# A change to a kernel

A Trainium2 kernel in Tile. Each change is traced through the code before it is run; then its result is given, and at the end why.

## The inputs

From the reference program:

~~~python
D_MODEL = 1024
BATCH = 1
SEQ = 512
DEPTH = 1
GRID_W = 64
CTX_LEN = 256
N_Q_HEADS = 8
N_KV_HEADS = 2
HEAD_DIM = 64
GROUP = N_Q_HEADS // N_KV_HEADS
ATTN_DIM = N_Q_HEADS * HEAD_DIM
KV_DIM = N_KV_HEADS * HEAD_DIM
CONV_DIM = D_MODEL - ATTN_DIM
MIX_DIM = ATTN_DIM + CONV_DIM
CONV_K = 3
OFF_K = ATTN_DIM
OFF_V = OFF_K + KV_DIM
OFF_B = OFF_V + KV_DIM
OFF_C = OFF_B + CONV_DIM
OFF_U = OFF_C + CONV_DIM
MIX_IN_DIM = OFF_U + CONV_DIM
D_FF = 2816
N_MOD = 9
ROPE_THETA = 10000.0
Q_BLOCK = 128
ATTN_SCALE = HEAD_DIM ** -0.5
EPS = 1e-6
D_MIX = D_MODEL
RET_HEADS = 4
RET_WIDTH = D_MIX // 2
RET_DK = RET_WIDTH // RET_HEADS
RET_DV = RET_WIDTH // RET_HEADS
GLA_HEADS = 4
GLA_WIDTH = D_MIX - RET_WIDTH
GLA_DV = GLA_WIDTH // GLA_HEADS
GLA_DK = GLA_DV // 2
GLA_RANK = 16
GLA_GATE_NORM = 16.0
CHUNK = 64
ROPE_BASE = 10000.0
N_KEYS = 128
N_EXPERTS = N_KEYS * N_KEYS
PEER_HEADS = 8
PEER_TOPK = 16
PEER_DQ = 256
PEER_BLOCK = 128
N_MOD_2 = 6
IN_COLS = sum(IN_SIZES)
def setup_inputs(seed=0):
    out = dict(first_inputs(seed))
    for name, value in second_inputs(seed + 1).items():
        if name != "x":
            out[name + "_2"] = value
    return out
def setup_inputs(seed=0):
    import zlib
    import numpy as np
    out = dict(_drawn_inputs(seed))
    spreads = {}
    factors = {'norm_ffn1': 4.836,
     'q_norm': 8.0,
     'k_norm': 8.0,
     'attn_out_norm': 3.888,
     'conv_out_norm': 3.896,
     'norm_ffn2': 5.283,
     'norm1_w_2': 5.11,
     'norm2_w_2': 4.561,
     'gla_gk_bias_f_2': 7.121,
     'gla_gk_bias_b_2': 7.716,
     'norm_f_w_2': 2.837}
    for name, (base, spread) in spreads.items():
        noise = np.random.default_rng([zlib.crc32(name.encode()), seed]).standard_normal(out[name].shape)
        drawn = base * np.exp(spread * noise) if base else spread * noise
        out[name] = __import__('jax').numpy.asarray(drawn.astype(out[name].dtype))
    for name, factor in factors.items():
        out[name] = (out[name] * factor).astype(out[name].dtype)
    return out
~~~

## The kernel

This version passes the check below. Parts that the changes do not touch are left out, as marked.

~~~python
from contextlib import ExitStack
import numpy as np
import concourse.bass as bass
import concourse.tile as tile
from concourse import mybir
F32 = mybir.dt.float32
F16 = mybir.dt.float16
U32 = mybir.dt.uint32
I32 = mybir.dt.int32
AF = mybir.ActivationFunctionType
ALU = mybir.AluOpType
AX = mybir.AxisListType.X
MUL, ADD, SUB = ALU.mult, ALU.add, ALU.subtract
P = 128
D = 1024
KT = 8
T = 512
NT = 4
TC = 256
DFF = 2816
NJ = 22
EPS = 1e-6
NEG = -3.0e38
WS = 64.0
AS = 0.125
US = 4.0
GS = 16.0
GPAT = "DPDP"
# ... lines 29 to 48 left out
    def rope(nf):
        inv = (f(10000.0) ** (-np.arange(nf, dtype=f) / f(nf))).astype(f)
        ang = np.concatenate([row[:, None] * inv, col[:, None] * inv], 1).astype(f)
        return [a.reshape(NT, P, 2 * nf).transpose(1, 0, 2).reshape(P, -1).astype(f) for a in (np.cos(ang), np.sin(ang))]
# ... lines 53 to 62 left out
class Rot:
    def __init__(self, items):
        self.items, self.i = items, 0
    def __call__(self):
        r = self.items[self.i % len(self.items)]
        self.i += 1
        return r
def shp(ap, shape):
    if len(shape) == 1:
        return ap
    names = "abcde"[:len(shape)]
    return ap.rearrange(f"p ({' '.join(names)}) -> p {' '.join(names)}", **dict(zip(names, shape)))
class Buf:
    def __init__(self, ap, off, n):
        self.ap, self.off, self.n = ap, off, n
    def f(self, *shape, at=0):
        n = int(np.prod(shape))
        assert at + n <= self.n
        return shp(self.ap[:, at:at + n], shape)
    def h(self, *shape, at=0):
        n = int(np.prod(shape))
        assert at % 2 == 0 and n % 2 == 0 and at + n <= 2 * self.n
        return shp(self.ap[:, at // 2:(at + n) // 2].bitcast(F16), shape)
    def u(self, *shape, at=0):
        n = int(np.prod(shape))
        return shp(self.ap[:, at:at + n].bitcast(U32), shape)
NARENA = 51900
def build(tc, A, cst, coff, out, stop=None, dbg=None):
# ... lines 91 to 93 left out
    sb = es.enter_context(tc.tile_pool(name="sb", bufs=1))
    psp = es.enter_context(tc.tile_pool(name="psp", bufs=1, space=bass.MemoryType.PSUM))
    drp = es.enter_context(tc.tile_pool(name="drp", bufs=1, space=bass.MemoryType.DRAM))
    es.enter_context(tc.manual_schedule())
    es.enter_context(nc.allow_non_contiguous_dma(reason="strided weight tiles"))
    V, S, G, PE, SP = nc.vector, nc.scalar, nc.gpsimd, nc.tensor, nc.sync
    arena = sb.tile([P, NARENA], F32, name="arena")
    holes = [(0, NARENA)]
    def al(n, top=False):
        n = -(-n // 8) * 8
        for i in (range(len(holes) - 1, -1, -1) if top else range(len(holes))):
            o, m = holes[i]
            if m >= n:
                if top:
                    holes[i] = (o, m - n)
                    b = Buf(arena[:, o + m - n:o + m], o + m - n, n)
                else:
                    holes[i] = (o + n, m - n)
                    b = Buf(arena[:, o:o + n], o, n)
                if holes[i][1] == 0:
                    holes.pop(i)
                return b
        raise MemoryError(f"arena: {n} wanted, {holes}")
    def fr(*bs):
        for b in bs:
            holes.append((b.off, b.n))
        holes.sort()
        i = 0
        while i + 1 < len(holes):
            if holes[i][0] + holes[i][1] == holes[i + 1][0]:
                holes[i] = (holes[i][0], holes[i][1] + holes[i + 1][1])
                holes.pop(i + 1)
            else:
                i += 1
    def room(n):
        return any(m >= n for _, m in holes)
    banks = [psp.tile([P, 512], F32, name=f"bank{i}") for i in range(8)]
    def checkpoint(name, ap):
        if dbg is not None and name in dbg:
            n = ap.shape[1:]
            o = dbg[name][:ap.shape[0], :int(np.prod(n))]
            if len(n) > 1:
                o = shp(o, tuple(n))
            G.dma_start(o, ap)
        if stop == name:
            raise Stop
    def mm(o, l, r, start=True, stop=True):
        PE.matmul(o, l, r, start=start, stop=stop)
    def tr(o, i):
        PE.transpose(o, i, (ident if i.dtype == F32 else ident16)[:i.shape[0], :i.shape[0]])
    def mm3(o, ws, xs, first=True, last=True):
        n = len(ws)
        for k in range(n):
            (wh, wl), (xh, xl) = ws[k], xs[k]
            mm(o, wh, xh, first and k == 0, False)
            mm(o, wh, xl, False, False)
            mm(o, wl, xh, False, last and k == n - 1)
    def act(o, i, f=AF.Copy, **kw):
        S.activation(o, i, f, **kw)
    flip = [0]
    def copy(o, i):
        flip[0] ^= 1
        if flip[0]:
            act(o, i)
        else:
            V.tensor_copy(o, i)
    def stt(o, a, s, b, op0, op1):
        V.scalar_tensor_tensor(o, a, s, b, op0=op0, op1=op1)
    def tt(o, a, b, op, e=None):
        (e or V).tensor_tensor(o, a, b, op=op)
    def tsc(o, a, s, op, s2=None, op2=None, e=None):
        if op2 is None:
            (e or V).tensor_scalar(o, a, s, None, op0=op)
        else:
            (e or V).tensor_scalar(o, a, s, s2, op0=op, op1=op2)
    W4 = {k: v[0] for k, v in A.items() if len(v.shape) == 4}
    W = {k: (v[0] if len(v.shape) == 3 and v.shape[0] == 1 else v) for k, v in A.items()}
    def cdma(o, key, eng=None):
        a, n = coff[key]
        (eng or S).dma_start(o, cst[:, a:a + n])
    NSTG, NRAW, NSPL = 2, 2, 5
    stg_free = [al(2048) for _ in range(NSTG)]
    raw_free = [al(2048) for _ in range(NRAW)]
    spl_free = [al(2048) for _ in range(NSPL)]
    q_load, q_raw, q_split = [], [], []
    staged, ready = {}, {}
    def pump_load():
        while q_load and stg_free:
            key, fn = q_load.pop(0)
            staged[key] = stg_free.pop(0)
            fn(staged[key])
            q_split.append(key)
        while q_raw and raw_free:
            key, fn = q_raw.pop(0)
            staged[key] = raw_free.pop(0)
            fn(staged[key])
    info = {}
    def pump_split(n=99):
        pump_load()
        while q_split and spl_free and n > 0:
            key = q_split.pop(0)
            b, s = staged.pop(key), spl_free.pop(0)
            m, sc_ = info[key]
            hi, lo = s.h(m), s.h(m, at=s.n)
            for c in range(0, m, 1024):
                e = min(c + 1024, m)
                act(hi[:, c:e], b.f(m)[:, c:e], scale=sc_)
                stt(lo[:, c:e], b.f(m)[:, c:e], sc_, hi[:, c:e], MUL, SUB)
            ready[key] = s
            stg_free.append(b)
            pump_load()
            n -= 1
    def need(key):
        while key not in ready:
            before = len(ready)
            pump_split(1)
            assert len(ready) > before, (key, q_split[:3], len(spl_free), len(stg_free), list(staged))
        return ready[key]
    def need_raw(key):
        pump_load()
        return staged[key]
    def done_raw(key):
        raw_free.append(staged.pop(key))
        pump_load()
    def done(key):
        spl_free.append(ready.pop(key))
    def ring(lst, n, size=2048):
        while len(lst) > n:
            fr(lst.pop())
        while len(lst) < n:
            lst.append(al(size))
    def wload(key, w, r0, nk, c0, ncol, raw=False, scale=WS):
        src = w[r0:r0 + nk * P, c0:c0 + ncol].rearrange("(k p) c -> p k c", p=P)
        info[key] = (nk * ncol, scale)
        (q_raw if raw else q_load).append((key, lambda b: SP.dma_start(b.f(nk, ncol), src)))
    def wk(b, nk, ncol, c0, n=P):
        h, l = b.h(nk, ncol), b.h(nk, ncol, at=2048)
        return [(h[:, k, c0:c0 + n], l[:, k, c0:c0 + n]) for k in range(nk)]
    small = lambda n: al(n).f(n)
    ident, ones, iota = small(P), small(P), small(P)
    ident16 = al(64).h(P)
    vec, mods, mods2, sc, eps, mcol = small(256), small(144), small(96), small(32), small(8)[:, 0:1], small(64)
    rst = al(768).f(768)
    tmpb = [al(512) for _ in range(3)]
    tmps = [b.f(512) for b in tmpb]
    tmp = Rot(tmps)
    m3 = mods.rearrange("p (n j) -> p n j", j=2)
    m23 = mods2.rearrange("p (n j) -> p n j", j=2)
    mcv = mcol.rearrange("p (a k) -> p a k", k=8)
# ... lines 243 to 245 left out
    vi, r = {}, [0, 0]
    def vrow(t, name, ap, n):
        S.dma_start(rows[t][r[t]:r[t] + n, :], ap)
        vi[name] = 128 * t + r[t]
        r[t] += n
# ... lines 251 to 261 left out
    b_xt, b_ct = al(4096), al(2048)
    xtok, ctok = b_xt.f(NT, D), b_ct.f(2, D)
    SP.dma_start(xtok, A["x"][0].rearrange("(a p) d -> p a d", p=P))
    SP.dma_start(ctok, A["ctx"][0].rearrange("(a p) d -> p a d", p=P))
    vrow(1, "b_mod", r8b(A["b_mod_2"]), 48)
    vrow(1, "final_norm", r8(A["final_norm"]), 8)
    vrow(1, "norm1", r8b(A["norm1_w_2"]), 8)
# ... lines 269 to 280 left out
    cols = lambda name, n: vec[:, vi[name]:vi[name] + n]
    scv = sc.rearrange("p (k j) -> p k j", j=4)
    act(sc.rearrange("p (k j) -> p j k", j=4), vec[:, 0:32].rearrange("p (j k) -> p j k", j=4), AF.Silu)
    for n in range(8):
        wload(("ada", n), W["w_ada"], 0, KT, 256 * n, 256, raw=True)
    rest = [("ada", n) for n in range(8, 36)] + [("mod", n) for n in range(24)]
    moditems = list(rest)
    def put_mod():
        if rest:
            kind, n = rest.pop(0)
            wload((kind, n), W["w_ada"] if kind == "ada" else W["w_mod_2"], 0, KT, 256 * n, 256, raw=True)
    for ch in range(11):
        for g in range(2):
            wload(("f1", ch, g), W["w_ffn1_in"], 0, KT, DFF * g + 256 * ch, 256)
            put_mod()
    for n in range(8):
        for hh in range(2):
            wload(("f1o", n, hh), W["w_ffn1_out"], 11 * P * hh, 11, P * n, P)
            put_mod()
            put_mod()
    b_x, b_c = al(4096), al(2048)
    xT, cT = b_x.f(KT, T), b_c.f(KT, TC)
    pump_load()
    bk = Rot(banks)
    for k in range(KT):
        b = bk()
        for a in range(NT):
            tr(b[:, P * a:P * a + P], xtok[:, a, P * k:P * k + P])
        copy(xT[:, k, :], b)
    for k in range(0, KT, 2):
        b = bk()
        for kk in range(2):
            for a in range(2):
                tr(b[:, 256 * kk + P * a:256 * kk + P * a + P], ctok[:, a, P * (k + kk):P * (k + kk) + P])
        copy(cT[:, k:k + 2, :], b.rearrange("p (a b) -> p a b", a=2))
    fr(b_xt, b_ct)
    checkpoint("xT", b_x.f(4096))
    def mods_pe(key, dst, bias, pair, b, b2):
        w = need_raw(key).f(KT, 256)
        for k in range(KT):
            mm(b[0:2, 0:256], scv[:, k, 2 * pair:2 * pair + 2], w[:, k, :], k == 0, k == KT - 1)
        done_raw(key)
        t = tmp()
        act(t[0:2, 0:256], b[0:2, 0:256])
        n0 = key[1] * 2
        for q in range(2):
            tr(b2[:, 2 * q:2 * q + 2], t[0:2, P * q:P * q + P])
        V.tensor_tensor(dst[:, n0:n0 + 2, :], b2[:, 0:4].rearrange("p (n j) -> p n j", j=2),
                        vec[:, bias + n0:bias + n0 + 2].unsqueeze(2).to_broadcast([P, 2, 2]), op=ADD)
    for n in range(8):
        mods_pe(("ada", n), m3, vi["b_ada"], 0, banks[n % 4], banks[4 + n % 4])
    checkpoint("mods01", mods[:, 0:32])
    macc = Rot([rst[:, 0:256], rst[:, 256:512], rst[:, 512:768]])
    def mods_dve(key, bank):
        kind, n = key
        ada = kind == "ada"
        both = n < 20 if ada else n < 8
        pair = 0 if ada else 1
        w = need_raw(key).f(KT, 256)
        accs = []
        for j in range(2 if both else 1):
            acc = macc()
            cl = lambda k: scv[:, k, 2 * pair + j:2 * pair + j + 1]
            tsc(acc, w[:, 0, :], cl(0), MUL)
            for k in range(1, KT):
                stt(acc, w[:, k, :], cl(k), acc, MUL, ADD)
            accs.append(acc)
        done_raw(key)
        return (key, accs, bank)
    def mods_fin(item):
        (kind, n), accs, bank = item
        dst, bias = (m3, vi["b_ada"]) if kind == "ada" else (m23, vi["b_mod"])
        na = len(accs)
        for j, acc in enumerate(accs):
            for q in range(2):
                tr(bank[:, 256 * j + P * q:256 * j + P * q + P], acc[:, P * q:P * q + P])
        d = dst[:, 2 * n:2 * n + 2, 0:na]
        V.tensor_reduce(d.rearrange("p n j -> p j n"), bank[:, 0:256 * na].rearrange("p (j n c) -> p j n c", j=na, n=2),
                        axis=AX, op=ADD)
        tt(d, d, vec[:, bias + 2 * n:bias + 2 * n + 2].unsqueeze(2).to_broadcast([P, 2, na]), ADD)
    pend = []
    def mhook(i):
        if pend:
            mods_fin(pend.pop(0))
        if moditems and moditems[0] in staged:
            pend.append(mods_dve(moditems.pop(0), banks[6 + (i & 1)]))
    def sumsq(srcs, bank, N):
        acc = tmps[0][:, :N]
        act(acc, srcs[0], AF.Square)
        for i, s_ in enumerate(srcs[1:]):
            q = tmps[1 + i % 2][:, :N]
            act(q, s_, AF.Square)
            tt(acc, acc, q, ADD)
        mm(bank[:, :N], ones, acc)
    def rstd(bank, N, n, o):
        act(o, bank[:, :N], AF.Sqrt, bias=eps, scale=1.0 / n)
        V.reciprocal(o, o)
    def split(src, hi, lo, add=0.0):
        if isinstance(add, float):
            act(hi, src)
            tt(lo, src, hi, SUB)
        else:
            act(hi, src, AF.Identity, bias=add)
            stt(lo, src, add, hi, ADD, SUB)
    def norm_mod(src, N, bank, r_, g, m, i_sh, i_sc, j, dst, mc):
        sumsq([src[:, k, :] for k in range(KT)], bank, N)
        rstd(bank, N, D, r_)
        stt(mcv[:, mc, :], m[:, 8 * i_sc:8 * i_sc + 8, j], 1.0, cols(g, 8), ADD, MUL)
        for k in range(KT):
            t = tmp()[:, :N]
            stt(t, src[:, k, :], mcv[:, mc, k:k + 1], r_, MUL, MUL)
            split(t, dst[0][:, k, :], dst[1][:, k, :], m[:, 8 * i_sh + k, j:j + 1])
    def hpair(b, n):
        return b.h(KT, n), b.h(KT, n, at=KT * n)
    hk = lambda h, a=None, b=None: [(h[0][:, k, a:b], h[1][:, k, a:b]) for k in range(h[0].shape[1])]
    b_h, b_hc = al(4096), al(2048)
    hx, hc = hpair(b_h, T), hpair(b_hc, TC)
    norm_mod(xT, T, banks[6], rst[:, 0:512], "norm_ffn1", m3, 0, 1, 0, hx, 0)
    norm_mod(cT, TC, banks[7], rst[:, 512:768], "norm_ffn1", m3, 0, 1, 1, hc, 1)
    checkpoint("h1", hx[0])
    checkpoint("h1l", hx[1])
    def ffn(tag, ctx, hook):
        N = 768 if ctx else 512
        acts = [al(N) for _ in range(NJ)]
        sets = Rot([(banks[0], banks[1], banks[2]), (banks[3], banks[4], banks[5])])
        X, C = hk(hx), (hk(hc) if ctx else None)
        for j in range(NJ):
            ch, jj = divmod(j, 2)
            b0, b1, b2 = sets()
            for g, b in ((0, b0), (1, b1)):
                w = wk(need((tag, ch, g)), KT, 256, P * jj)
                mm3(b, w, X)
                if ctx:
                    mm3(b2[:, 256 * g:256 * g + 256], w, C)
                if jj == 1:
                    done((tag, ch, g))
            a = acts[j]
            ah, al_ = a.h(N), a.h(N, at=N)
            t1 = tmp()
            act(t1, b0, AF.Silu, scale=1.0 / WS)
            stt(t1, b1, AS / WS, t1, MUL, MUL)
            split(t1, ah[:, 0:512], al_[:, 0:512])
            if ctx:
                t2 = tmp()[:, 0:256]
                act(t2, b2[:, 0:256], AF.Silu, scale=1.0 / WS)
                stt(t2, b2[:, 256:512], AS / WS, t2, MUL, MUL)
                split(t2, ah[:, 512:768], al_[:, 512:768])
            hook(2 * j)
            pump_split(1)
            hook(2 * j + 1)
            pump_split(1)
        return acts
    def ffn_out(tag, acts, ctx, gx, gc, hook):
        N = 768 if ctx else 512
        sets = Rot([(banks[0], banks[1]), (banks[2], banks[3])])
        A_ = [(a.h(N), a.h(N, at=N)) for a in acts]
        for n in range(KT):
            b0, b1 = sets()
            for hh in range(2):
                w = wk(need((tag, n, hh)), 11, P, 0)
                aa = A_[11 * hh:11 * hh + 11]
                mm3(b0, w, [(h[:, 0:512], l[:, 0:512]) for h, l in aa], hh == 0, hh == 1)
                if ctx:
                    mm3(b1[:, 0:256], w, [(h[:, 512:768], l[:, 512:768]) for h, l in aa], hh == 0, hh == 1)
                done((tag, n, hh))
                hook(2 * n + hh)
                if hh == 0:
                    pump_split(1)
                hook(2 * n + hh)
            stt(xT[:, n, :], b0, gx[:, n:n + 1], xT[:, n, :], MUL, ADD)
            if ctx:
                stt(cT[:, n, :], b1[:, 0:256], gc[:, n:n + 1], cT[:, n, :], MUL, ADD)
            pump_split(1)
        fr(*acts)
    acts = ffn("f1", True, mhook)
    for ch in range(9):
        wload(("mix", ch), W["w_mix_in"], 0, KT, 256 * ch, 256)
    for n in range(4):
        wload(("mixo", n), W["w_mix_out"], 0, KT, 256 * n, 256)
    for ch in range(11):
# ... lines 461 to 463 left out
        for hh in range(2):
            wload(("f2o", n, hh), W["w_ffn2_out"], 11 * P * hh, 11, P * n, P)
    wload(("inc", "lr"), W["w_in_2"], 0, KT, 3584, 32)
    for ch in (2, 3, 4, 5, 9, 10, 11):
        wload(("inc", ch), W["w_in_2"], 0, KT, 256 * ch, 256)
    for ch in (0, 1, 2, 3, 4, 5, 6, 7, "lr", 8, 9, 10, 11, 12, 13):
# ... lines 470 to 477 left out
    HG = 0.5 / (WS * AS)
    tsc(mcv[:, 2:4, :], m3[:, 16:24, :].rearrange("p k j -> p j k"), HG, MUL)
    ffn_out("f1o", acts, True, mcv[:, 2, :], mcv[:, 3, :], mhook)
    while moditems or pend:
        mhook(0)
        mhook(1)
    checkpoint("modsx", m3[:, :, 0])
    checkpoint("mods2", m23[:, :, 0])
# ... lines 486 to 488 left out
    norm_mod(cT, TC, banks[7], rst[:, 512:768], "norm_mix", m3, 3, 4, 1, hc, 1)
    norm_mod(xT, T, banks[6], rst[:, 0:512], "norm_mix", m3, 3, 4, 0, hx, 0)
# ... lines 491 to 496 left out
    IW = 1.0 / WS
    hxk, hck = hk(hx), hk(hc)
    def tokmm(o, h, tt_, w):
        xs = [(a[:, P * tt_:P * tt_ + P], b[:, P * tt_:P * tt_ + P]) for a, b in h]
        mm3(o, xs, w)
    def put_v(st, src):
        vs = src.rearrange("p (g d) -> p g d", g=2)
        act(v2[:, st, :, 1, :], vs, scale=IW)
        stt(v2[:, st, :, 0, :], vs, IW, v2[:, st, :, 1, :], MUL, SUB)
        G.tensor_copy(v2[:, st, :, 2, :], v2[:, st, :, 0, :])
# ... lines 507 to 512 left out
        b, b2 = banks[2 + 2 * (a % 2)], banks[3 + 2 * (a % 2)]
# ... lines 514 to 519 left out
    for ch in range(3):
# ... lines 521 to 528 left out
    bk = Rot([banks[6], banks[7], banks[0], banks[1]])
    for ch in range(3, 9):
# ... lines 531 to 549 left out
    cdma(b_rp.f(128, at=128), "sin1")
# ... lines 551 to 555 left out
    G.tensor_tensor(sq, allqk, allqk, op=MUL)
    V.tensor_reduce(ss, sq, axis=AX, op=ADD)
    act(ss, ss, AF.Sqrt, bias=eps, scale=1.0 / 64)
# ... lines 559 to 581 left out
    for o, n, src in ((0, 2, kct), (2, NT, rof[:, :, 8:10, :])):
# ... lines 583 to 588 left out
    bk = Rot(banks)
# ... lines 590 to 611 left out
        s_ = spair()
# ... lines 613 to 615 left out
        for j, (c0, c1) in enumerate(((0, 512), (512, 768))):
# ... lines 617 to 620 left out
        for j, (c0, c1) in enumerate(((0, 512), (512, 768))):
            act(p[:, c0:c1], s_[j][:, 0:c1 - c0], AF.Exp, bias=n[:, 2:3], accum_out=sums[:, a, h, j:j + 1])
        return p
    def ptrans(h, a, p):
        if a == 0:
            pT[h] = b_pt[h % 2].h(6, 2, T)
        for c in range(2):
            b = ptr()
            for i in range(3):
                tr(b[:, P * i:P * i + P], p[:, P * (3 * c + i):P * (3 * c + i) + P])
            src = b[:, 0:384].rearrange("p (s t) -> p s t", s=3)
            hi = pT[h][:, 3 * c:3 * c + 3, 0, P * a:P * a + P]
            act(hi, src)
            tt(pT[h][:, 3 * c:3 * c + 3, 1, P * a:P * a + P], src, hi, SUB)
    def pv(h):
        g, e = h // 4, h % 2
        b = banks[7]
        for st in range(6):
            lh = v2[:, st, g, 1:3] if e == 0 else v2[:, st, g, 0:2]
            lh = lh.rearrange("p a d -> p (a d)")
            for i in range(2):
                mm(b, lh, pT[h][:, st, i, :], st == 0 and i == 0, st == 5 and i == 1)
        t = tmp()
        m0, x0 = 64 * e, 64 * (1 - e)
        act(t[m0:m0 + 64, :], b[x0:x0 + 64, :])
        tt(oT[m0:m0 + 64, h // 2, :], b[m0:m0 + 64, :], t[m0:m0 + 64, :], ADD)
    prev = None
# ... lines 648 to 653 left out
        prev = (*u, p)
# ... lines 655 to 671 left out
        t, t2 = tmp(), tmp()
# ... lines 673 to 678 left out
    for i, (src, g, bank) in enumerate(((gb, "conv_out", banks[6]), (oT, "attn_out", banks[7]))):
        sumsq([src[:, k, :] for k in range(4)], bank, T)
        rstd(bank, T, 512, rst[:, 0:512])
# ... lines 682 to 687 left out
    tsc(mcv[:, 2, :], m3[:, 40:48, 0], IW, MUL)
    def proj_add(tag, gate, src, hook=lambda n: None):
        bk = Rot(banks[0:4])
        for n in range(4):
            w = need((tag, n))
            for q in range(2):
                b = bk()
                mm3(b, wk(w, KT, 256, P * q), src)
                nn = 2 * n + q
                stt(xT[:, nn, :], b, gate[:, nn:nn + 1], xT[:, nn, :], MUL, ADD)
            done((tag, n))
            pump_split(1)
            hook(n)
# ... lines 701 to 703 left out
    acts = ffn("f2", False, lambda i: None)
    tsc(mcv[:, 2, :], m3[:, 64:72, 0], HG, MUL)
    ffn_out("f2o", acts, False, mcv[:, 2, :], None, lambda i: None)
    checkpoint("x3", b_x.f(4096))
    sumsq([xT[:, k, :] for k in range(KT)], banks[6], T)
    rstd(banks[6], T, D, rst[:, 0:512])
# ... lines 710 to 714 left out
    DK = b_lg.f(8, 8, at=32)
# ... lines 716 to 737 left out
    TM = b_T.f(6 * P)
# ... lines 739 to 743 left out
    GU = b_gu.f(512)
# ... lines 745 to 750 left out
    SR = lambda d, c: bSR[d, c].f(4, P)
    SG = lambda d, c: bSG[d, c].f(2, 256)
    for b in bSG.values():
        G.memset(b.f(512), 0.0)
    def log_decay(h, nt, la, w):
        b_l = al(P)
        L_ = b_l.f(P)
# ... lines 758 to 760 left out
        t1, t2 = tmps[0], tmps[1]
# ... lines 762 to 777 left out
    IN2 = {"rq": (0, 2), "rk": (2, 2), "rv": (4, 2), "rg": (6, 2), "gq": (8, 1), "gk": (9, 1), "gv": (10, 2), "gg": (12, 2)}
    def tokproj(tag, name, h, nt, evac):
        c, n = IN2[name]
        ws = [wk(need((tag, c + i)), KT, 256, 0, 256) for i in range(n)]
        bk = Rot(banks[0:4])
        for a in range(nt):
            b = bk()
            for i in range(n):
                tokmm(b[:, 256 * i:256 * i + 256], h, a, ws[i])
            evac(a, b[:, 0:256 * n])
        for i in range(n):
            done((tag, c + i))
    b_ct, b_c, b_hc = al(2048), al(2048), al(2048)
    ctok, cT, hc = b_ct.f(2, D), b_c.f(KT, TC), hpair(b_hc, TC)
    S.dma_start(ctok, A["ctx_2"][0].rearrange("(a p) d -> p a d", p=P))
    bk = Rot(banks)
    for k in range(0, KT, 2):
        b = bk()
        for kk in range(2):
# ... lines 797 to 802 left out
    RKS = 128.0 ** -0.5
# ... lines 804 to 814 left out
    for d in range(2):
# ... lines 816 to 822 left out
        copy(SR(d, 0 if d == 0 else 3), banks[d].rearrange("p (h v) -> p h v", h=4))
    def diag(d, c, src):
        for a in range(2):
            copy(SG(d, c)[64 * a:64 * a + 64, :, P * a:P * a + P], src[64 * a:64 * a + 64, :, P * a:P * a + P])
# ... lines 827 to 853 left out
    cdma(b_r2.f(256, at=256), "sin2")
    for b_ in (b_rq, b_rk):
        x_ = b_.f(NT, 4, 2, 64)
# ... lines 857 to 867 left out
        x_ = b_.f(NT, 512)
# ... lines 869 to 889 left out
    M = b_M.f(4, P)
    Q = b_Q.f(2, 4, P)
# ... lines 892 to 925 left out
        e, s_ = (t.rearrange("p (h v) -> p h v", h=4) for t in (ef, sf))
        ov = o.rearrange("p (h v) -> p h v", h=4)
        act(s_, ov, AF.Square)
        V.tensor_reduce(st, s_, axis=AX, op=ADD)
        act(st, st, AF.Sqrt, bias=eps, scale=1.0 / P)
# ... lines 931 to 1018 left out
    X = [b.f(2, 2, P) for b in b_X[:2]]
# ... lines 1020 to 1023 left out
        cs = slice(P * c, P * c + P)
# ... lines 1025 to 1060 left out
    b_h = al(4096)
    hx = hpair(b_h, T)
# ... lines 1063 to 1068 left out
        for hh in range(2):
# ... lines 1070 to 1079 left out
    NE, GE = P, 8
    NGR = NE // GE
    ring(spl_free, 2)
    ring(raw_free, 0)
# ... lines 1084 to 1089 left out
    def dn_load():
        e = se[0]
        if e < NE:
            SP.dma_start(b_dn[e % 2].f(D), W["peer_down_2"][P * e:P * e + P, :])
            se[0] += 1
# ... lines 1095 to 1109 left out
    def s_mm():
        e = se[2]
        se[2] += 1
        dt_ = b_DT[e % 2]
        dh, dl = dt_.h(KT, P), dt_.h(KT, P, at=1024)
        b = sbk()
        mm3(b[:, 0:ND], [(dh[:, k], dl[:, k]) for k in range(KT)], Xd)
        sg[e] = al(ND, top=True)
        act(sg[e].f(ND), b[:, 0:ND], AF.Gelu, scale=IW)
    def s_step():
        s_tr()
        s_mm()
    for _ in range(2):
        dn_load()
    NV = NT * 8 * 2 * 16
    b_V, b_I, b_TS, b_PO = al(NV), al(NV), al(NV // 2), al(NV // 2)
    Vt, It = b_V.f(NT, 8, 32), b_I.u(NT, 8, 32)
    TS, PO = b_TS.f(NT, 8, 16), b_PO.u(NT, 8, 16)
# ... lines 1128 to 1131 left out
    def top16(v, i, x):
        V.max(v[:, 0:8], x)
        V.max_index(i[:, 0:8], v[:, 0:8], x)
        V.match_replace(x, v[:, 0:8], x, NEG)
        V.max(v[:, 8:16], x)
        V.max_index(i[:, 8:16], v[:, 8:16], x)
    bgq, cands = [], []
    def bg(n):
        for _ in range(min(n, len(bgq))):
            bgq.pop(0)()
    def second(h, a, cd):
        top16(TS[:, a, h], PO[:, a, h], cd)
    def first(h, a, sv):
        for i in range(2):
            top16(Vt[:, a, h, 16 * i:16 * i + 16], It[:, a, h, 16 * i:16 * i + 16], sv[:, i])
        cd = cr()
        tt(cd.f(16, 16), Vt[:, a, h, 0:16].unsqueeze(2).to_broadcast([P, 16, 16]),
           Vt[:, a, h, 16:32].unsqueeze(1).to_broadcast([P, 16, 16]), ADD, G)
        cands.append((h, a, cd.f(256)))
        if len(cands) > 1:
            second(*cands.pop(0))
# ... lines 1153 to 1165 left out
        for aa in range(2):
# ... lines 1167 to 1230 left out
    gscr = drp.tile([NB, P, P, 32], F32, name="gscr")
# ... lines 1232 to 1235 left out
    def gates_out(b, nb, q):
        Gs = b_Gs[nb % 2].f(P, 32)
        act(Gs[:, :, 4 * q:4 * q + 4], b.rearrange("p (t i) -> p i t", t=4))
        if q == 7:
            SP.dma_start(gscr[nb], Gs)
    def gates(a, hook):
        hkT = b_hkT.f(2, 3, P)[:, a % 2]
        for q in range(32):
# ... lines 1244 to 1262 left out
    def ghook(q):
        if q % 8 == 3 and se[2] < 25:
            s_step()
        if q % 4 == 1:
            pump_split(1)
# ... lines 1268 to 1287 left out
        acc, ac = b_acc.f(D), b_ac.f(P)
        ix = b_ix.ap[:, 0:P].bitcast(I32)
        nr = len(b_row)
        def issue(n):
            if n < 2 * P:
                G.indirect_dma_start(out=b_row[n % nr].f(D), out_offset=None,
                                     in_=W["peer_down_2" if n < P else "peer_up_2"],
                                     in_offset=bass.IndirectOffsetOnAxis(ap=ix[:, n % P:n % P + 1], axis=0))
# ... lines 1296 to 1310 left out
    def step(g, n=1):
        for _ in range(n):
            if next(g, 1):
                return
    b_Gt = [al(4 * ND) for _ in range(2)]
    wt = {}
    def load_gates(gr, hf):
        if gr < NGR:
            SP.dma_start(b_Gt[hf].f(NB, 4, 32),
                         gscr[:, :, GE * gr + 4 * hf:GE * gr + 4 * hf + 4, :].rearrange("b p i t -> p b i t"))
    def w_prep(e):
        if e >= NE:
            return
        gt = b_Gt[e // 4 % 2].f(NB, 4, 32)[:, :, e % 4, :]
        t = tmp()[:, 0:ND]
        stt(t.rearrange("p (b t) -> p b t", t=32), sg[e].f(NB, 32), GS, gt, MUL, MUL)
        wt[e] = (sg[e].h(ND), sg[e].h(ND, at=ND))
        split(t, *wt[e])
        if e % 4 == 3:
            load_gates(e // GE + 1, e // 4 % 2)
# ... lines 1331 to 1365 left out
    for _ in range(2 * P):
# ... lines 1367 to 1394 left out
_INS = ["x", "c", "ctx", "c_ctx", "w_ada", "b_ada", "norm_ffn1", "w_ffn1_in", "w_ffn1_out", "norm_mix", "w_mix_in",
# ... lines 1396 to 1399 left out
def kernel(**inputs):
# ... lines 1401 to 1404 left out
    for name in _INS:
        a = np.ascontiguousarray(inputs[name])
        arrays[f"in_{name}_dram"] = a
        args[name] = nc.dram_tensor(f"in_{name}_dram", a.shape, mybir.dt.from_np(a.dtype), kind="ExternalInput").ap()
    cst, coff = constants()
    arrays["const_dram"] = cst
    cst_ap = nc.dram_tensor("const_dram", cst.shape, F32, kind="ExternalInput").ap()
    out = nc.dram_tensor("out_0_dram", (1, T, D), F32, kind="ExternalOutput").ap()
# ... lines 1413 to 1417 left out
~~~

## The check

Each version is built for the chip and then run in the instruction-level simulator with its race detector on. The run must end, and the outputs must be finite and agree with the reference within bounds. A version can fail by a data race, a semaphore race, a deadlock, NaN or inf, wrong values, a read of memory that it has not written, or a refusal by the build. The simulator fills memory that was never written with NaN and refuses most reads of bytes that still belong to an earlier tile. Tile gives a tile its slot at its first write; tiles of one tag take their slots in the order in which the code first writes them, while other ready work may be reordered; a deadlock over slots is found when the kernel is built. The race detector takes semaphore waits and drains, with what follows from them, as order. Queue order serves between TensorE's matmuls and transposes, except in the row-tile case below; on another engine it does not order a compute instruction's write after an earlier compute instruction's read, whatever the distance. It also counts as data races, when nothing orders them, two engines on one PSUM bank and 32-partition quadrant, reads included; two matmuls from different row tiles of one tiling mode into one bank and quadrant; and two Pool instructions in which different Q7 cores both read or both write the same 16 partitions, the cores being counted from each operand's start partition. A wait on an engine's compute instruction covers its earlier compute instructions. Most reads of SBUF or PSUM bytes last written under another tensor's name are refused, padding included.

## Change 1, to the kernel above

~~~diff
--- before.py
+++ after.py
@@ -171,9 +171,9 @@
     def cdma(o, key, eng=None):
         a, n = coff[key]
         (eng or S).dma_start(o, cst[:, a:a + n])
-    NSTG, NRAW, NSPL = 2, 2, 5
+    NSTG, NSPL = 2, 5
     stg_free = [al(2048) for _ in range(NSTG)]
-    raw_free = [al(2048) for _ in range(NRAW)]
+    raw_free = []
     spl_free = [al(2048) for _ in range(NSPL)]
     q_load, q_raw, q_split = [], [], []
     staged, ready = {}, {}
@@ -183,6 +183,7 @@
             staged[key] = stg_free.pop(0)
             fn(staged[key])
             q_split.append(key)
+    def pump_raw():
         while q_raw and raw_free:
             key, fn = q_raw.pop(0)
             staged[key] = raw_free.pop(0)
@@ -210,11 +211,11 @@
             assert len(ready) > before, (key, q_split[:3], len(spl_free), len(stg_free), list(staged))
         return ready[key]
     def need_raw(key):
-        pump_load()
+        pump_raw()
         return staged[key]
     def done_raw(key):
         raw_free.append(staged.pop(key))
-        pump_load()
+        pump_raw()
     def done(key):
         spl_free.append(ready.pop(key))
     def ring(lst, n, size=2048):
@@ -222,10 +223,14 @@
             fr(lst.pop())
         while len(lst) < n:
             lst.append(al(size))
-    def wload(key, w, r0, nk, c0, ncol, raw=False, scale=WS):
+    def wload(key, w, r0, nk, c0, ncol, scale=WS):
         src = w[r0:r0 + nk * P, c0:c0 + ncol].rearrange("(k p) c -> p k c", p=P)
         info[key] = (nk * ncol, scale)
-        (q_raw if raw else q_load).append((key, lambda b: SP.dma_start(b.f(nk, ncol), src)))
+        q_load.append((key, lambda b: SP.dma_start(b.f(nk, ncol), src)))
+    def rload(key, eng):
+        kind, c, h = key
+        src = W["w_ada" if kind == "ada" else "w_mod_2"][512 * h:512 * h + 512, 512 * c:512 * c + 512]
+        q_raw.append((key, lambda b: eng.dma_start(b.f(4, 512), src.rearrange("(k p) c -> p k c", p=P))))
     def wk(b, nk, ncol, c0, n=P):
         h, l = b.h(nk, ncol), b.h(nk, ncol, at=2048)
         return [(h[:, k, c0:c0 + n], l[:, k, c0:c0 + n]) for k in range(nk)]
@@ -261,8 +266,22 @@
     vrow(0, "norm_ffn2", r8b(A["norm_ffn2"]), 8)
     b_xt, b_ct = al(4096), al(2048)
     xtok, ctok = b_xt.f(NT, D), b_ct.f(2, D)
-    SP.dma_start(xtok, A["x"][0].rearrange("(a p) d -> p a d", p=P))
-    SP.dma_start(ctok, A["ctx"][0].rearrange("(a p) d -> p a d", p=P))
+    for hh in range(2):
+        SP.dma_start(xtok[:, 2 * hh:2 * hh + 2], A["x"][0, 256 * hh:256 * hh + 256].rearrange("(a p) d -> p a d", p=P))
+    for ch in range(11):
+        for g in range(2):
+            wload(("f1", ch, g), W["w_ffn1_in"], 0, KT, DFF * g + 256 * ch, 256)
+    for n in range(8):
+        for hh in range(2):
+            wload(("f1o", n, hh), W["w_ffn1_out"], 11 * P * hh, 11, P * n, P)
+    ring(raw_free, 8)
+    for c in (2, 0, 1, 3):
+        if c == 3:
+            pump_load()
+            SP.dma_start(ctok, A["ctx"][0].rearrange("(a p) d -> p a d", p=P))
+        for h in range(2):
+            rload(("ada", c, h), SP)
+        pump_raw()
     vrow(1, "b_mod", r8b(A["b_mod_2"]), 48)
     vrow(1, "final_norm", r8(A["final_norm"]), 8)
     vrow(1, "norm1", r8b(A["norm1_w_2"]), 8)
@@ -281,100 +300,19 @@
     cols = lambda name, n: vec[:, vi[name]:vi[name] + n]
     scv = sc.rearrange("p (k j) -> p k j", j=4)
     act(sc.rearrange("p (k j) -> p j k", j=4), vec[:, 0:32].rearrange("p (j k) -> p j k", j=4), AF.Silu)
-    for n in range(8):
-        wload(("ada", n), W["w_ada"], 0, KT, 256 * n, 256, raw=True)
-    rest = [("ada", n) for n in range(8, 36)] + [("mod", n) for n in range(24)]
-    moditems = list(rest)
-    def put_mod():
-        if rest:
-            kind, n = rest.pop(0)
-            wload((kind, n), W["w_ada"] if kind == "ada" else W["w_mod_2"], 0, KT, 256 * n, 256, raw=True)
-    for ch in range(11):
-        for g in range(2):
-            wload(("f1", ch, g), W["w_ffn1_in"], 0, KT, DFF * g + 256 * ch, 256)
-            put_mod()
-    for n in range(8):
-        for hh in range(2):
-            wload(("f1o", n, hh), W["w_ffn1_out"], 11 * P * hh, 11, P * n, P)
-            put_mod()
-            put_mod()
-    b_x, b_c = al(4096), al(2048)
-    xT, cT = b_x.f(KT, T), b_c.f(KT, TC)
-    pump_load()
-    bk = Rot(banks)
-    for k in range(KT):
-        b = bk()
-        for a in range(NT):
-            tr(b[:, P * a:P * a + P], xtok[:, a, P * k:P * k + P])
-        copy(xT[:, k, :], b)
-    for k in range(0, KT, 2):
-        b = bk()
-        for kk in range(2):
-            for a in range(2):
-                tr(b[:, 256 * kk + P * a:256 * kk + P * a + P], ctok[:, a, P * (k + kk):P * (k + kk) + P])
-        copy(cT[:, k:k + 2, :], b.rearrange("p (a b) -> p a b", a=2))
-    fr(b_xt, b_ct)
-    checkpoint("xT", b_x.f(4096))
-    def mods_pe(key, dst, bias, pair, b, b2):
-        w = need_raw(key).f(KT, 256)
-        for k in range(KT):
-            mm(b[0:2, 0:256], scv[:, k, 2 * pair:2 * pair + 2], w[:, k, :], k == 0, k == KT - 1)
-        done_raw(key)
-        t = tmp()
-        act(t[0:2, 0:256], b[0:2, 0:256])
-        n0 = key[1] * 2
-        for q in range(2):
-            tr(b2[:, 2 * q:2 * q + 2], t[0:2, P * q:P * q + P])
-        V.tensor_tensor(dst[:, n0:n0 + 2, :], b2[:, 0:4].rearrange("p (n j) -> p n j", j=2),
-                        vec[:, bias + n0:bias + n0 + 2].unsqueeze(2).to_broadcast([P, 2, 2]), op=ADD)
-    for n in range(8):
-        mods_pe(("ada", n), m3, vi["b_ada"], 0, banks[n % 4], banks[4 + n % 4])
-    checkpoint("mods01", mods[:, 0:32])
-    macc = Rot([rst[:, 0:256], rst[:, 256:512], rst[:, 512:768]])
-    def mods_dve(key, bank):
-        kind, n = key
-        ada = kind == "ada"
-        both = n < 20 if ada else n < 8
-        pair = 0 if ada else 1
-        w = need_raw(key).f(KT, 256)
-        accs = []
-        for j in range(2 if both else 1):
-            acc = macc()
-            cl = lambda k: scv[:, k, 2 * pair + j:2 * pair + j + 1]
-            tsc(acc, w[:, 0, :], cl(0), MUL)
-            for k in range(1, KT):
-                stt(acc, w[:, k, :], cl(k), acc, MUL, ADD)
-            accs.append(acc)
-        done_raw(key)
-        return (key, accs, bank)
-    def mods_fin(item):
-        (kind, n), accs, bank = item
-        dst, bias = (m3, vi["b_ada"]) if kind == "ada" else (m23, vi["b_mod"])
-        na = len(accs)
-        for j, acc in enumerate(accs):
-            for q in range(2):
-                tr(bank[:, 256 * j + P * q:256 * j + P * q + P], acc[:, P * q:P * q + P])
-        d = dst[:, 2 * n:2 * n + 2, 0:na]
-        V.tensor_reduce(d.rearrange("p n j -> p j n"), bank[:, 0:256 * na].rearrange("p (j n c) -> p j n c", j=na, n=2),
-                        axis=AX, op=ADD)
-        tt(d, d, vec[:, bias + 2 * n:bias + 2 * n + 2].unsqueeze(2).to_broadcast([P, 2, na]), ADD)
-    pend = []
-    def mhook(i):
-        if pend:
-            mods_fin(pend.pop(0))
-        if moditems and moditems[0] in staged:
-            pend.append(mods_dve(moditems.pop(0), banks[6 + (i & 1)]))
-    def sumsq(srcs, bank, N):
-        acc = tmps[0][:, :N]
-        act(acc, srcs[0], AF.Square)
-        for i, s_ in enumerate(srcs[1:]):
-            q = tmps[1 + i % 2][:, :N]
-            act(q, s_, AF.Square)
-            tt(acc, acc, q, ADD)
-        mm(bank[:, :N], ones, acc)
-    def rstd(bank, N, n, o):
-        act(o, bank[:, :N], AF.Sqrt, bias=eps, scale=1.0 / n)
-        V.reciprocal(o, o)
+    XA, XB, XC = slice(0, 256), slice(256, 512), slice(512, 768)
+    def ssq(r_, src, first):
+        if first:
+            act(r_, src, AF.Square)
+        else:
+            t = tmp()[:, :src.shape[-1]]
+            act(t, src, AF.Square)
+            tt(r_, r_, t, ADD)
+    def rstd(r_, n, bank):
+        b = bank[:, :r_.shape[-1]]
+        mm(b, ones, r_)
+        act(r_, b, AF.Sqrt, bias=eps, scale=1.0 / n)
+        V.reciprocal(r_, r_)
     def split(src, hi, lo, add=0.0):
         if isinstance(add, float):
             act(hi, src)
@@ -382,75 +320,197 @@
         else:
             act(hi, src, AF.Identity, bias=add)
             stt(lo, src, add, hi, ADD, SUB)
+    def coef(mc, g, m, i_sc, j):
+        stt(mcv[:, mc, :], m[:, 8 * i_sc:8 * i_sc + 8, j], 1.0, cols(g, 8), ADD, MUL)
+    def modnorm(src, r_, mc, m, i_sh, j, hi, lo):
+        for k in range(KT):
+            t = tmp()[:, :src.shape[-1]]
+            stt(t, src[:, k], mcv[:, mc, k:k + 1], r_, MUL, MUL)
+            split(t, hi[:, k], lo[:, k], m[:, 8 * i_sh + k, j:j + 1])
     def norm_mod(src, N, bank, r_, g, m, i_sh, i_sc, j, dst, mc):
-        sumsq([src[:, k, :] for k in range(KT)], bank, N)
-        rstd(bank, N, D, r_)
-        stt(mcv[:, mc, :], m[:, 8 * i_sc:8 * i_sc + 8, j], 1.0, cols(g, 8), ADD, MUL)
         for k in range(KT):
-            t = tmp()[:, :N]
-            stt(t, src[:, k, :], mcv[:, mc, k:k + 1], r_, MUL, MUL)
-            split(t, dst[0][:, k, :], dst[1][:, k, :], m[:, 8 * i_sh + k, j:j + 1])
+            ssq(r_, src[:, k, :], k == 0)
+        rstd(r_, D, bank)
+        coef(mc, g, m, i_sc, j)
+        modnorm(src, r_, mc, m, i_sh, j, *dst)
     def hpair(b, n):
         return b.h(KT, n), b.h(KT, n, at=KT * n)
-    hk = lambda h, a=None, b=None: [(h[0][:, k, a:b], h[1][:, k, a:b]) for k in range(h[0].shape[1])]
+    hk = lambda h, cs=slice(None): [(h[0][:, k, cs], h[1][:, k, cs]) for k in range(h[0].shape[1])]
+    b_x, b_c = al(4096), al(2048)
+    xT, cT = b_x.f(KT, T), b_c.f(KT, TC)
+    bk = Rot(banks)
+    def to_features(tok, dst):
+        for k in range(0, KT, 2):
+            b = bk()
+            for kk in range(2):
+                for a in range(2):
+                    tr(b[:, 256 * kk + P * a:256 * kk + P * a + P], tok[:, a, P * (k + kk):P * (k + kk) + P])
+            copy(dst[:, k:k + 2], b.rearrange("p (a b) -> p a b", a=2))
+    for hh, cs in ((0, XA), (1, XB)):
+        to_features(xtok[:, 2 * hh:2 * hh + 2], xT[:, :, cs])
+        for k in range(KT):
+            ssq(rst[:, cs], xT[:, k, cs], k == 0)
+    fr(b_xt)
+    checkpoint("xT", b_x.f(4096))
+    items = [("ada", c, h) for c in range(4, 18) for h in range(2)] + [("mod", c, h) for c in range(12) for h in range(2)]
+    b_m1 = al(512)
+    macc = [rst[:, 0:512], b_m1.f(512)]
+    pend = []
+    def mods_of(kind):
+        return (m3, vi["b_ada"]) if kind == "ada" else (m23, vi["b_mod"])
+    def mods_half(key):
+        kind, c, h = key
+        na = 2 if c < (10 if kind == "ada" else 4) else 1
+        w = need_raw(key).f(4, 512)
+        for j in range(na):
+            for k in range(4):
+                cl = scv[:, 4 * h + k, 2 * (kind == "mod") + j:][:, 0:1]
+                if h == 0 and k == 0:
+                    tsc(macc[j], w[:, k], cl, MUL)
+                else:
+                    stt(macc[j], w[:, k], cl, macc[j], MUL, ADD)
+        done_raw(key)
+        if h == 1:
+            pend.append((kind, c, na))
+    def mods_fin(kind, c, na):
+        m, bias = mods_of(kind)
+        d = m[:, 4 * c:4 * c + 4, 0:na]
+        for j in range(na):
+            bank = banks[6 + j]
+            for q in range(4):
+                tr(bank[:, P * q:P * q + P], macc[j][:, P * q:P * q + P])
+            V.tensor_reduce(d[:, :, j], bank.rearrange("p (n c) -> p n c", n=4), axis=AX, op=ADD)
+        tt(d, d, vec[:, bias + 4 * c:bias + 4 * c + 4].unsqueeze(2).to_broadcast([P, 4, na]), ADD)
+    def mhook():
+        if pend:
+            mods_fin(*pend.pop())
+        if items and items[0] in staged:
+            mods_half(items.pop(0))
+    b_m2 = al(1024)
+    macc = [b_m2.f(512), b_m2.f(512, at=512)]
+    for h in range(2):
+        mods_half(("ada", 2, h))
+    for n, c in enumerate((0, 1, 3)):
+        b, b2 = banks[2 * n], banks[2 * n + 1]
+        for k in range(KT):
+            mm(b[0:2], scv[:, k, 0:2], need_raw(("ada", c, k // 4)).f(4, 512)[:, k % 4], k == 0, k == KT - 1)
+        t = tmp()
+        act(t[0:2], b[0:2])
+        for q in range(4):
+            tr(b2[:, 2 * q:2 * q + 2], t[0:2, P * q:P * q + P])
+        tt(m3[:, 4 * c:4 * c + 4, :], b2[:, 0:8].rearrange("p (n j) -> p n j", j=2),
+           vec[:, vi["b_ada"] + 4 * c:vi["b_ada"] + 4 * c + 4].unsqueeze(2).to_broadcast([P, 4, 2]), ADD)
+        if n == 0:
+            mods_fin(*pend.pop())
+            for cs in (XA, XB):
+                rstd(rst[:, cs], D, banks[6])
+            to_features(ctok, cT)
+            for k in range(KT):
+                ssq(rst[:, XC], cT[:, k], k == 0)
+            fr(b_ct)
+            pump_split(2)
+        if n == 1:
+            rstd(rst[:, XC], D, banks[7])
+    fr(b_m2)
+    for c in (0, 1, 3):
+        for h in range(2):
+            done_raw(("ada", c, h))
+    ring(raw_free, 2)
+    for key in items[:36]:
+        rload(key, G)
+    pump_raw()
+    checkpoint("mods01", mods[:, 0:32])
     b_h, b_hc = al(4096), al(2048)
     hx, hc = hpair(b_h, T), hpair(b_hc, TC)
-    norm_mod(xT, T, banks[6], rst[:, 0:512], "norm_ffn1", m3, 0, 1, 0, hx, 0)
-    norm_mod(cT, TC, banks[7], rst[:, 512:768], "norm_ffn1", m3, 0, 1, 1, hc, 1)
+    coef(0, "norm_ffn1", m3, 1, 0)
+    coef(1, "norm_ffn1", m3, 1, 1)
+    for cs in (XA, XB):
+        modnorm(xT[:, :, cs], rst[:, cs], 0, m3, 0, 0, hx[0][:, :, cs], hx[1][:, :, cs])
+    modnorm(cT, rst[:, XC], 1, m3, 0, 1, *hc)
     checkpoint("h1", hx[0])
     checkpoint("h1l", hx[1])
+    macc = [rst[:, 0:512], b_m1.f(512)]
+    def kouter(jobs):
+        for k in range(KT):
+            for o, w, x in jobs:
+                (wh, wl), (xh, xl) = w[k], x[k]
+                mm(o, wh, xh, k == 0, False)
+                mm(o, wh, xl, False, False)
+                mm(o, wl, xh, False, k == KT - 1)
     def ffn(tag, ctx, hook):
         N = 768 if ctx else 512
-        acts = [al(N) for _ in range(NJ)]
+        acts = []
         sets = Rot([(banks[0], banks[1], banks[2]), (banks[3], banks[4], banks[5])])
-        X, C = hk(hx), (hk(hc) if ctx else None)
-        for j in range(NJ):
-            ch, jj = divmod(j, 2)
-            b0, b1, b2 = sets()
-            for g, b in ((0, b0), (1, b1)):
-                w = wk(need((tag, ch, g)), KT, 256, P * jj)
-                mm3(b, w, X)
+        C = hk(hc) if ctx else None
+        for ch in range(11):
+            bs = [sets(), sets()]
+            ws = [[wk(need((tag, ch, g)), KT, 256, P * jj) for g in range(2)] for jj in range(2)]
+            if ch == 0:
+                for cs in (XA, XB):
+                    kouter([(bs[jj][g][:, cs], ws[jj][g], hk(hx, cs)) for jj in range(2) for g in range(2)])
+            for jj in range(2):
+                b0, b1, b2 = bs[jj]
+                for g in range(2):
+                    if ch:
+                        mm3(bs[jj][g], ws[jj][g], hk(hx))
+                    if ctx:
+                        mm3(b2[:, 256 * g:256 * g + 256], ws[jj][g], C)
+                    if jj == 1:
+                        done((tag, ch, g))
+                acts.append(al(N))
+                a = acts[-1]
+                ah, al_ = a.h(N), a.h(N, at=N)
+                t1 = tmp()
+                act(t1, b0, AF.Silu, scale=1.0 / WS)
+                stt(t1, b1, AS / WS, t1, MUL, MUL)
+                split(t1, ah[:, 0:512], al_[:, 0:512])
                 if ctx:
-                    mm3(b2[:, 256 * g:256 * g + 256], w, C)
-                if jj == 1:
-                    done((tag, ch, g))
-            a = acts[j]
-            ah, al_ = a.h(N), a.h(N, at=N)
-            t1 = tmp()
-            act(t1, b0, AF.Silu, scale=1.0 / WS)
-            stt(t1, b1, AS / WS, t1, MUL, MUL)
-            split(t1, ah[:, 0:512], al_[:, 0:512])
-            if ctx:
-                t2 = tmp()[:, 0:256]
-                act(t2, b2[:, 0:256], AF.Silu, scale=1.0 / WS)
-                stt(t2, b2[:, 256:512], AS / WS, t2, MUL, MUL)
-                split(t2, ah[:, 512:768], al_[:, 512:768])
-            hook(2 * j)
-            pump_split(1)
-            hook(2 * j + 1)
-            pump_split(1)
+                    t2 = tmp()[:, 0:256]
+                    act(t2, b2[:, 0:256], AF.Silu, scale=1.0 / WS)
+                    stt(t2, b2[:, 256:512], AS / WS, t2, MUL, MUL)
+                    split(t2, ah[:, 512:768], al_[:, 512:768])
+                pump_split(1)
+                hook()
+                pump_split(1)
         return acts
     def ffn_out(tag, acts, ctx, gx, gc, hook):
         N = 768 if ctx else 512
         sets = Rot([(banks[0], banks[1]), (banks[2], banks[3])])
         A_ = [(a.h(N), a.h(N, at=N)) for a in acts]
-        for n in range(KT):
+        part = lambda hh, cs: [(h[:, cs], l[:, cs]) for h, l in A_[11 * hh:11 * hh + 11]]
+        X_ = slice(0, 512)
+        def evac(n, cs, b):
+            x_, g = (cT[:, n], gc) if cs is XC else (xT[:, n, cs], gx)
+            stt(x_, b, g[:, n:n + 1], x_, MUL, ADD)
+            ssq(rst[:, cs], x_, n == 0)
+        for n in range(KT - 1):
             b0, b1 = sets()
             for hh in range(2):
                 w = wk(need((tag, n, hh)), 11, P, 0)
-                aa = A_[11 * hh:11 * hh + 11]
-                mm3(b0, w, [(h[:, 0:512], l[:, 0:512]) for h, l in aa], hh == 0, hh == 1)
+                mm3(b0, w, part(hh, X_), hh == 0, hh == 1)
                 if ctx:
-                    mm3(b1[:, 0:256], w, [(h[:, 512:768], l[:, 512:768]) for h, l in aa], hh == 0, hh == 1)
+                    mm3(b1[:, 0:256], w, part(hh, XC), hh == 0, hh == 1)
                 done((tag, n, hh))
-                hook(2 * n + hh)
-                if hh == 0:
-                    pump_split(1)
-                hook(2 * n + hh)
-            stt(xT[:, n, :], b0, gx[:, n:n + 1], xT[:, n, :], MUL, ADD)
+                hook()
+                pump_split(1)
+            evac(n, X_, b0)
             if ctx:
-                stt(cT[:, n, :], b1[:, 0:256], gc[:, n:n + 1], cT[:, n, :], MUL, ADD)
+                evac(n, XC, b1[:, 0:256])
             pump_split(1)
+        n = KT - 1
+        ws = [wk(need((tag, n, hh)), 11, P, 0) for hh in range(2)]
+        prev = None
+        for i, cs in enumerate(([XC] if ctx else []) + [XA, XB]):
+            b = banks[4 + i][:, 0:256]
+            for hh in range(2):
+                mm3(b, ws[hh], part(hh, cs), hh == 0, hh == 1)
+                if hh == 0 and prev is not None:
+                    rstd(rst[:, prev], D, banks[7])
+            evac(n, cs, b)
+            prev = cs
+        rstd(rst[:, prev], D, banks[7])
+        for hh in range(2):
+            done((tag, n, hh))
         fr(*acts)
     acts = ffn("f1", True, mhook)
     for ch in range(9):
@@ -477,17 +537,22 @@
         wload(("wq", h), W["peer_w_q_2"], 0, KT, 256 * h, 256)
     HG = 0.5 / (WS * AS)
     tsc(mcv[:, 2:4, :], m3[:, 16:24, :].rearrange("p k j -> p j k"), HG, MUL)
+    macc = [b_h.f(512), b_h.f(512, at=512)]
     ffn_out("f1o", acts, True, mcv[:, 2, :], mcv[:, 3, :], mhook)
-    while moditems or pend:
-        mhook(0)
-        mhook(1)
+    assert len(items) == 16
+    ring(raw_free, 0)
+    while pend:
+        mods_fin(*pend.pop())
+    fr(b_m1)
     checkpoint("modsx", m3[:, :, 0])
-    checkpoint("mods2", m23[:, :, 0])
     checkpoint("mods2c", m23[:, 0:16, 1])
     checkpoint("x1", b_x.f(4096))
     checkpoint("c1", b_c.f(2048))
-    norm_mod(cT, TC, banks[7], rst[:, 512:768], "norm_mix", m3, 3, 4, 1, hc, 1)
-    norm_mod(xT, T, banks[6], rst[:, 0:512], "norm_mix", m3, 3, 4, 0, hx, 0)
+    coef(0, "norm_mix", m3, 4, 0)
+    coef(1, "norm_mix", m3, 4, 1)
+    modnorm(cT, rst[:, XC], 1, m3, 3, 1, *hc)
+    for cs in (XA, XB):
+        modnorm(xT[:, :, cs], rst[:, cs], 0, m3, 3, 0, hx[0][:, :, cs], hx[1][:, :, cs])
     b_qk = al(NT * 640 + 256)
     qkt = b_qk.f(NT, 10, 64)
     kct = b_qk.f(2, 2, 64, at=NT * 640)
@@ -677,8 +742,9 @@
     fr(b_cu)
     checkpoint("sc", b_gb.f(2048))
     for i, (src, g, bank) in enumerate(((gb, "conv_out", banks[6]), (oT, "attn_out", banks[7]))):
-        sumsq([src[:, k, :] for k in range(4)], bank, T)
-        rstd(bank, T, 512, rst[:, 0:512])
+        for k in range(4):
+            ssq(rst[:, 0:512], src[:, k], k == 0)
+        rstd(rst[:, 0:512], 512, bank)
         for k in range(4):
             kk = k + 4 * (1 - i)
             t = tmp()
@@ -701,12 +767,20 @@
     proj_add("mixo", mcv[:, 2, :], hxk)
     checkpoint("x2", b_x.f(4096))
     norm_mod(xT, T, banks[6], rst[:, 0:512], "norm_ffn2", m3, 6, 7, 0, hx, 0)
-    acts = ffn("f2", False, lambda i: None)
+    b_m1 = al(512)
+    macc = [b_m1.f(512)]
+    ring(raw_free, 2)
+    for key in items:
+        rload(key, G)
+    acts = ffn("f2", False, mhook)
+    while pend:
+        mods_fin(*pend.pop())
+    ring(raw_free, 0)
+    fr(b_m1)
     tsc(mcv[:, 2, :], m3[:, 64:72, 0], HG, MUL)
-    ffn_out("f2o", acts, False, mcv[:, 2, :], None, lambda i: None)
+    ffn_out("f2o", acts, False, mcv[:, 2, :], None, lambda: None)
     checkpoint("x3", b_x.f(4096))
-    sumsq([xT[:, k, :] for k in range(KT)], banks[6], T)
-    rstd(banks[6], T, D, rst[:, 0:512])
+    checkpoint("mods2", m23[:, :, 0])
     for k in range(KT):
         stt(xT[:, k, :], xT[:, k, :], col("final_norm", k), rst[:, 0:512], MUL, MUL)
     checkpoint("x4", b_x.f(4096))
@@ -1080,7 +1154,6 @@
     NE, GE = P, 8
     NGR = NE // GE
     ring(spl_free, 2)
-    ring(raw_free, 0)
     b_DT = [al(1024) for _ in range(2)]
     b_dn = [al(1024) for _ in range(2)]
     sg, se = {}, [0, 0, 0]
~~~

### Trace

1. The hunks in order.
 - Loader: `raw_free` starts empty, `pump_raw` is split from `pump_load`, and `rload` stages [512,512] halves as `b.f(4, 512)`, which is 2048 words.
 - Start: x is loaded in two halves; f1 and f1o loads are queued; the raw ring grows to 8; ada chunks 2, 0, 1, 3 are staged.
 - Helpers: `ssq`, `rstd`, `coef` and `modnorm` replace `sumsq` and the old norm, with running squares in `rst`.
 - Modulation: `items` holds 52 halves; `macc` is a rebindable list; `mods_fin`, which `mhook` calls, uses banks 6 and 7.
 - `ffn`: k-outer first chunk, acts allocated lazily, one hook per j. `ffn_out`: the last n is split by columns, with `rst` collecting squares.
 - After f1: `macc` moves to `b_h`, the ring goes to 0, and the remaining 16 halves run inside f2.

2. Staging of the first eight halves. `ring(raw_free, 8)` gives eight buffers, and 4 chunks x 2 halves fill them. `mods_half(("ada", 2, h))` releases two, and chunks 0, 1, 3 release six later. `need_raw` therefore always finds its key. The matmul output `b[0:2]` is [2,512] F32, one bank, contracting 128 partitions with `start` at k=0 and `stop` at k=7. Legal.

3. Does the chunk 2 total survive? `macc` is `b_m2` while both halves accumulate, and `mods_fin(*pend.pop())` runs at n=0, before `fr(b_m2)` and before the next rebinding. That handover closes. `rstd(rst[:, cs], D, banks[6])` follows it on banks[6]; Tile's tracking of the bank orders the pair.

4. Arena in f1, in words of 4 bytes.
 - Permanent: rings 7 x 2048 = 14336; small buffers 128x3+64+256+144+96+32+8+64+768+1536 = 3352; together 17688. Lines 243 to 245, which set up `rows`, are left out, so any space they take is not counted.
 - Then b_xt to 21784, b_ct to 23832, eight raws to 40216, b_x to 44312, b_c to 46360.
 - b_m1 takes 17688 to 18200. After the frees, b_h takes 18200 to 22296 and leaves 1536. The two kept raws end at 27928; b_hc takes to 29976 and leaves 10240. The tail holds 5540.
 - Acts of 768: 2 + 13 + 7 = 22, exactly NJ. Total 51480 of 51900 words, or 205920 of 207600 bytes. It fits on the printed lines.

5. Number of hooks. `rload` queues `items[:36]`, two are staged, and each `done_raw` pumps the next, so `items[0] in staged` is true at each hook. `ffn` calls `hook()` once per j: 22 calls. `ffn_out` calls it for n=0..6 and two hh: 14 calls. 22+14=36, and 52-36=16 satisfies `assert len(items) == 16`.

6. Trips inside f1, with `macc = [rst[:, 0:512], b_m1.f(512)]`.
 - Hook 0: item ("ada",4,0), `tsc` starts both totals.
 - Hook 1: ("ada",4,1), then `pend.append(("ada", 4, 2))`.
 - Hook 2: `mods_fin` reads these totals, then chunk 5 overwrites them. Correct.
 - Hook 20: finishes chunk 13, then starts chunk 14. Since 14 >= 10, `na` is 1.
 - Hook 21: item ("ada",14,1) completes chunk 14 in `rst[:, 0:512]`, and `pend` holds ("ada",14,1), the last number being `na`.

7. Is that pending item finished before `macc` changes? `ffn` returns after hook 21. The printed lines then queue weights and run the HG `tsc`, followed by `macc = [b_h.f(512), b_h.f(512, at=512)]`. `pend` stores only kind, c and na, not the accumulator; the old code stored `accs` in the item. `mods_fin` looks up `macc[j]` when called, through the enclosing variable of `build`.
 The first hook of `ffn_out` (n=0, hh=0) therefore transposes `b_h.f(512)`, and the total in `rst` is lost: `evac(0, X_, b0)` overwrites it with a square. The visible lines do not drain `pend`. The left-out lines 461 to 463 and 470 to 477 stand among weight queues and are not known.

8. What do those bytes hold? `hx` is `b_h.h(KT, T)`, so the first 512 words are fp16 pairs of h1's high parts, k=0 and 1. They were written under the same arena tile, so no unwritten read is reported, and the access is ordered. No race follows, just the wrong data.
 Finite fp16 seen as the top half of an F32 has exponent bits that are not all ones, so each word is finite. Its size is distorted: an fp16 value in [2,4) becomes 2 to 2^9, [4,8) becomes 2^9 to 2^17, [8,16) becomes 2^17 to 2^25.

9. Where it lands. `mods_fin` writes `m3[:, 56:60, 0]`, which is half of i_sc=7, the scale of `norm_ffn2`. Each value is a sum of 128 such words plus a bias. h1 carries the `norm_ffn1` gain, raised by 4.836, so elements above 4 are likely common and sums of thousands to millions are expected.
 `coef` multiplies by the `norm_ffn2` gain; `modnorm` then calls `split`, whose high part is fp16. Above 65504 that becomes inf, and `stt(lo, src, add, hi, ADD, SUB)` yields -inf, so the matmul sums become NaN. Even if h fits, silu(g)*u times AS grows with the square of h and can overflow in the acts' `split`. A smaller garbage scale would give finite wrong values; base weights are not shown.

10. Remaining places. The end of f1o drains `pend` with `macc` still on `b_h`, before `modnorm` rewrites hx. That closes. In f2, mod chunks 4 to 11 have na=1, so the one-element `macc` suffices, and 16 halves fit in 22 hooks. `rst` keeps the x sums, which `rstd` in `ffn_out` finishes for `final_norm`. The k-outer groups write XA and then XB of one bank: the second `start` clears bits over the whole bank, but by the Trainium skill's PSUM page data stays, and the XA group is already complete.

11. Weighing: the lost chunk 14 total is certain on every schedule, decided while building. No printed line refuses the build or leaves an access unordered. Corrupt scales of `norm_ffn2` most likely overflow fp16 and produce inf and NaN in f2; finite wrong values are the second possibility.

Verdict before the run: it produces NaN or inf (chance of passing: 4 in 100).

### Result

The version produced NaN or inf.

~~~text
NonfiniteError: arena_65 has 32702 nonfinite elements, 99.798583984375%
~~~

## Trying a fix

Steps 7 to 9 found this. The count 32702 at 99.798583984375% implies 32768 elements, 128 x 256, likely one `XA` slice of `hx` read by f2's first `kouter`. A repair must finish the pending chunk 14 while `macc` still names `rst` and `b_m1`.

~~~diff
--- before.py
+++ after.py
@@ -538,4 +538,6 @@
     HG = 0.5 / (WS * AS)
     tsc(mcv[:, 2:4, :], m3[:, 16:24, :].rearrange("p k j -> p j k"), HG, MUL)
+    while pend:
+        mods_fin(*pend.pop())
     macc = [b_h.f(512), b_h.f(512, at=512)]
     ffn_out("f1o", acts, True, mcv[:, 2, :], mcv[:, 3, :], mhook)
~~~

The drain transposes the chunk 14 total from `rst[:, 0:512]` before `macc` moves and before `evac` reuses `rst`, so `m3[:, 56:60, 0]` gets its true values. Hooks still take one half each, 22 and 14, so 16 items remain, and no arena space is added. The other rebindings find `pend` empty. Fault-free values past f2 have not yet been seen; a hidden race or wrong value in the later phase is the remaining risk, judged small. Chance of passing: 87 in 100.

The patched version read memory that it had not written, or went out of bounds.

~~~text
RuntimeError: Attempt to read data for sbuf tensor arena_65 (id: 6) accessed memory that's uninitialized
~~~

### A second try, on top of the first

The first fault is gone: the nonfinite read no longer stops the run, and another fault that it hid now shows. The message names only `arena_65` and unwritten bytes. The change took raw loads out of `pump_load`. Before f2, `ring(raw_free, 2)` and `rload` fill the queue, but nothing calls `pump_raw`. Only `need_raw` and `done_raw` would, and `mhook` reaches them only when `items[0] in staged`. So all 22 hooks do nothing, the 16 halves of mod chunks 4 to 11 never run, and `m23[:, 16:48, 0]` stays unwritten until the second block, likely its mixing gate, reads it. Step 10 counted the hooks but not this start. The queue needs one `pump_raw()` after its loop; the f1 site and the opening loads already have theirs.

~~~diff
--- before.py
+++ after.py
@@ -775,4 +775,5 @@
     for key in items:
         rload(key, G)
+    pump_raw()
     acts = ffn("f2", False, mhook)
     while pend:
~~~

Two halves are staged before hook 0, and each `done_raw` stages the next, so hooks 0 to 15 take all 16 halves and hook 16 finishes chunk 11. Each has `na` of 1, so one `macc` entry serves. Both raw buffers are back in `raw_free` before `ring(raw_free, 0)`, and the arena total is unchanged. Banks 6 and 7 are outside f2's sets. The left-out later phases could still hide a fault. Chance of passing: 88 in 100.

The patched version passed the check.

The run bears out both patches together: the drain and `pump_raw()` cure the two faults, though `pump_raw()` was not tested without the drain; the patched version was not run on a chip. Nothing of the change is given up. Try 1's "must finish the pending chunk 14 while `macc` still names `rst`" is too strict: `pend` could carry the accumulators, since the first hook precedes `evac`. The "mixing gate" guess rests on left-out lines.

## Why change 1 failed

The deciding rule is the code's: a pending total must be read from the buffer that received it. Before the change `mods_dve` returned its `accs` inside the item, so no later assignment could redirect `mods_fin`.

The second rule is the code's too: a queued load is staged only when its own pump runs. Before the change every `pump_load` also served the raw queue, and each `pump_split` called it, so no refill needed a pump of its own. A chip would execute the same wrong reads.

The trace in hindsight. Steps 6 to 9 decided the first fault. The first result agrees with step 9's overflow. That base weights are not shown made the magnitude there a guess.

Step 10's "16 halves fit in 22 hooks" holds as a count but not as a run: zero of the 16 run in f2, so the end of step 1, "the remaining 16 halves run inside f2", is false. `rload` only appends to `q_raw`, and the two calls that pump lie behind the test of `staged`. The trace so missed the second fault. The run after the first try shows that it fails the check by itself once the first is cured. The left-out lines in step 7 evidently did not drain `pend`.

To carry over. When deferred work looks up a rebindable buffer, check at each rebinding whether the hooks run so far leave an item pending; here an even count, 22, does. When loading is split into its own pump, check that each queue refill is pumped before a test for staged keys.
